# A change to a kernel

A Trainium2 kernel in Tile for eight cores. Each change is traced through the code before it is run; then its result is given, and at the end why.

## The inputs

From the reference program:

~~~python
D_MODEL = 1024
BATCH = 1
SEQ = 512
DEPTH = 1
HEAD_DIM = 64
N_HEADS_MOBA = 8
N_HEADS_DSA = 8
ROT_DIM = HEAD_DIM // 4
ROPE_THETA = 500000.0
MOBA_BLOCK = 256
MOBA_TOPK = 3
MOBA_Q_CHUNK = 16
IDX_HEADS = 8
IDX_DIM = 64
DSA_TOPK_MAX = 256
DSA_Q_CHUNK = 64
N_GROUPS = 4
EXPERTS_PER_GROUP = 8
N_EXPERTS = N_GROUPS * EXPERTS_PER_GROUP
EXPERT_TOPK = 2
D_EXPERT = 512
MOE_ROWS = 256
PLE_DIM = 256
RMS_EPS = 1e-6
A_W = N_HEADS_MOBA * HEAD_DIM
B_W = N_HEADS_DSA * HEAD_DIM
IQ_W = IDX_HEADS * IDX_DIM
IN_SPLITS = (A_W, A_W, A_W, B_W, B_W, B_W, IQ_W, IDX_DIM, IDX_HEADS, D_MODEL, D_MODEL)
IN_COLS = sum(IN_SPLITS)
kernel_name = "hybrid_moba_dsa_hiermoe_ple"
_drawn_inputs = setup_float32
def setup_float32(seed: int = 0) -> dict:
    key = jax.random.key(0)
    ks = jax.random.split(key, 20)
    f32 = jnp.float32
    nrm = lambda k, shape, fan_in: jax.random.normal(k, shape, f32) * (fan_in ** -0.5)
    gain = lambda k: 1.0 + 0.05 * jax.random.normal(k, (DEPTH, D_MODEL), f32)
    return {
        "x": jax.random.normal(ks[0], (BATCH, SEQ, D_MODEL), f32),
        "p": jax.random.normal(ks[1], (DEPTH, BATCH, SEQ, PLE_DIM), f32),
        "g_attn": gain(ks[2]),
        "w_in": nrm(ks[3], (DEPTH, D_MODEL, IN_COLS), D_MODEL),
        "w_br_a": nrm(ks[4], (DEPTH, A_W, D_MODEL), A_W),
        "w_br_b": nrm(ks[5], (DEPTH, B_W, D_MODEL), B_W),
        "w_out": nrm(ks[6], (DEPTH, D_MODEL, D_MODEL), D_MODEL),
        "g_ffn": gain(ks[7]),
        "w_grp": nrm(ks[8], (DEPTH, D_MODEL, N_GROUPS), D_MODEL),
        "b_grp": 0.01 * jax.random.normal(ks[9], (DEPTH, N_GROUPS), f32),
        "w_rt": nrm(ks[10], (DEPTH, D_MODEL, N_EXPERTS), D_MODEL),
        "b_rt": 0.01 * jax.random.normal(ks[11], (DEPTH, N_EXPERTS), f32),
        "w_gate": nrm(ks[12], (DEPTH, N_EXPERTS, D_MODEL, D_EXPERT), D_MODEL),
        "w_up": nrm(ks[13], (DEPTH, N_EXPERTS, D_MODEL, D_EXPERT), D_MODEL),
        "w_down": nrm(ks[14], (DEPTH, N_EXPERTS, D_EXPERT, D_MODEL), D_EXPERT),
        "g_ple": gain(ks[15]),
        "w_ple_gate": nrm(ks[16], (DEPTH, D_MODEL, D_MODEL), D_MODEL),
        "w_ple_proj": nrm(ks[17], (DEPTH, PLE_DIM, D_MODEL), PLE_DIM),
        "g_final": 1.0 + 0.05 * jax.random.normal(ks[18], (D_MODEL,), f32),
    }
def setup_float32(seed=0):
    import zlib
    import numpy as np
    out = dict(_drawn_inputs(seed))
    spreads = {}
    factors = {'b_grp': 11.523, 'b_rt': 4.321, 'g_ple': 6.316}
    for name, (base, spread) in spreads.items():
        noise = np.random.default_rng([zlib.crc32(name.encode()), seed]).standard_normal(out[name].shape)
        drawn = base * np.exp(spread * noise) if base else spread * noise
        out[name] = __import__('jax').numpy.asarray(drawn.astype(out[name].dtype))
    for name, factor in factors.items():
        out[name] = (out[name] * factor).astype(out[name].dtype)
    return out
def setup_inputs():
    return {k: jnp.asarray(v).astype(jnp.bfloat16) for k, v in setup_float32(0).items()}
~~~

## The kernel

This version passes the check below. Parts that the changes do not touch are left out, as marked.

~~~python
from contextlib import ExitStack
import numpy as np
import ml_dtypes
import concourse.bass as bass
from concourse import mybir
F32 = mybir.dt.float32
BF = mybir.dt.bfloat16
U32 = mybir.dt.uint32
I32 = mybir.dt.int32
ALU = mybir.AluOpType
ACT = mybir.ActivationFunctionType
AX = mybir.AxisListType
# ... lines 13 to 15 left out
NEG = -1.0e30
# ... lines 17 to 25 left out
def _constants():
    p = np.arange(128)
    ident = np.eye(128)
    perm = np.zeros((128, 128))
# ... lines 30 to 33 left out
    inv = 1.0 / (500000.0 ** (np.arange(0, 16, 2, dtype=np.float64) / 16.0))
    ang = np.arange(512, dtype=np.float64)[None, :] * inv[:, None]
    cos = np.ones((128, 512))
    sin = np.zeros((128, 512))
    for b in (0, 64):
        cos[b:b + 8] = np.cos(ang)
        cos[b + 8:b + 16] = np.cos(ang)
        sin[b:b + 8] = np.sin(ang)
        sin[b + 8:b + 16] = np.sin(ang)
    tri = np.where(p[None, :] > p[:, None], NEG, 0.0)
    selz = np.zeros((2, 2, 128, 128))
    for kh in range(2):
        for half in range(2):
            for q in range(64):
                selz[kh, half, kh * 64 + q, half * 64 + q] = NEG
    t64 = np.arange(64)
    trilt = np.zeros((128, 128))
    trilt[:64] = (t64[:, None] < (p[None, :] % 64)).astype(np.float64)
    ones = np.zeros((128, 128))
# ... lines 53 to 59 stand in the diff
    pair = (p[:, None] % 64 == p[None, :] % 64).astype(np.float64)
    swap = (p[:, None] == (p[None, :] + 64) % 128).astype(np.float64)
    half1 = np.broadcast_to((p[:, None] >= 64), (128, 1)).astype(np.float64)
    iota32 = np.broadcast_to(np.arange(32)[None, :], (128, 32))
    grpid = np.broadcast_to((np.arange(32) // 8)[None, :], (128, 32))
    fparts = dict(identf=ident, keyidx=keyidx, pidtab=pidtab, pair=pair, swap=swap, half1=half1,
                  iota32=iota32, grpid=grpid)
    def pack(d, dt):
        off, o, arrs = {}, 0, []
        for k, v in d.items():
            off[k] = (o, v.shape[1])
# ... lines 71 to 80 stand in the diff
    V, S, G, T = nc.vector, nc.scalar, nc.gpsimd, nc.tensor
    x_d = ins["x"][0]
    w_in = ins["w_in"][0]
    with tc.sbuf_pool(name="wts", bufs=1) as wp, \
            tc.sbuf_pool(name="rot", bufs=2) as rp, ExitStack() as phase, \
            tc.psum_pool(name="psx", bufs=1) as pxp, tc.psum_pool(name="ps", bufs=7) as pp:
        sb = phase.enter_context(tc.sbuf_pool(name="early", bufs=1))
        def ps(dt=F32, w=512, name="ps"):
            return pp.tile([128, w], dt, name=name, tag="ps")
        gate_on = [None]
        def load(out, in_):
            d = nc.sync.dma_start(out=out, in_=in_)
            if gate_on[0] is not None:
                tc.add_manual_dep(d.ins, gate_on[0].ins.name,
                                  mybir.DependencyInfo(mybir.DependencyClass.Sync, mybir.DependencyReason.DATA),
                                  reason="exchange first")
            return d
        def exchange(dst, src, stay=False, **pat):
            with tc.collective(replica_groups=GROUPS, shared_outs=[dst], sems=1) as cc:
                inc = cc.remote_dma_broadcast_einops(dst, src, remote_sem=cc.sems[0], **pat)
                cc.wait_inc(cc.sems[0], inc, acquire=[dst])
                trig = cc.last_trigger
            if not stay:
                gate_on[0] = trig
        def kp(ap):
            return ap.rearrange("(k p) f -> p k f", p=128)
        spid = nc.sync.partition_id()
# ... lines 108 to 124 stand in the diff
        load(cf[:], cf_dram[:, :])
# ... lines 126 to 132 stand in the diff
            o, w = cb_off[n]
            return cb[:, o:o + w]
        def CF(n):
            o, w = cf_off[n]
            return cf[:, o:o + w]
# ... lines 138 to 144 stand in the diff
        xo = wp.tile([128, 512], BF, name="xo")
        for dh in range(2):
            load(xo[dh * 64:dh * 64 + 64, :], x_d[bass.ds(spid * 64, 64), dh * 512:dh * 512 + 512])
        po = sb.tile([64, 256], BF, name="po")
        load(po[:], ins["p"][0, 0][bass.ds(spid * 64, 64), :])
        wrt = wp.tile([128, 8, 36], BF, name="wrt")
        load(wrt[:, :, 0:4], kp(ins["w_grp"][0]))
        load(wrt[:, :, 4:36], kp(ins["w_rt"][0]))
        brt = wp.tile([128, 36], BF, name="brt")
        load(brt[:, 0:4], ins["b_grp"][0:1, :].to_broadcast([128, 4]))
        load(brt[:, 4:36], ins["b_rt"][0:1, :].to_broadcast([128, 32]))
        gfin = wp.tile([128, 512], BF, name="gfin")
# ... lines 157 to 167 stand in the diff
            wu[e] = wp.tile([128, 8, 512], BF, name=f"wu{e}")
            wd[e] = wp.tile([128, 4, 1024], BF, name=f"wd{e}")
        def load_g(e):
            load(wg[e][:], kp(ins["w_gate"][0, e]))
        def load_u(e):
# ... lines 173 to 179 stand in the diff
        neg1 = wp.tile([128, 1], F32, name="neg1")
        V.memset(neg1[:], -1.0)
        onesf = sb.tile([128, 128], F32, name="onesf")
        V.memset(onesf[:], 1.0)
        def rstd_of(ssq, n, name):
            ms = rp.tile([128, n], F32, name=name + "ms", tag="rms_ms")
            V.tensor_scalar(ms[:], ssq, 1.0 / 1024.0, EPS, ALU.mult, ALU.add)
            r = rp.tile([128, n], F32, name=name + "r", tag="rms_r")
            G.tensor_tensor(r[:], ms[:], half_neg[:, 0:n], ALU.pow)
            return r
        manual = tc.manual_schedule(engines={ENG.DVE, ENG.Activation, ENG.Pool, ENG.PE})
        manual.__enter__()
        hT = sb.tile([128, 8, 512], BF, name="hT")
        ssq4 = sb.tile([128, 4], F32, name="ssq4")
# ... lines 194 to 203 stand in the diff
        def evac_x(j):
            t3 = tps[j][:].rearrange("p (k t) -> p k t", k=8)
            S.activation(hT[:, 0:4, j * 128:(j + 1) * 128], t3[:, 0:4], ACT.Copy)
            V.tensor_copy(hT[:, 4:8, j * 128:(j + 1) * 128], t3[:, 4:8])
# ... lines 208 to 233 stand in the diff
        ms = sb.tile([128, 4], F32, name="ms")
        rc = sb.tile([128, 4], F32, name="rc")
        V.tensor_scalar(ms[:], ssq4[:], 1.0 / 1024.0, EPS, ALU.mult, ALU.add)
        G.tensor_tensor(rc[:], ms[:], half_neg[:, 0:4], ALU.pow)
        dg = sb.tile([128, 4, 128], F32, name="dg")
        for j in range(4):
            G.tensor_scalar(dg[:, j, :], CF("identf"), rc[:, j:j + 1], None, ALU.mult)
        pid64 = sb.tile([128, 1], F32, name="pid64")
        V.tensor_copy(pid64[:], CF("pidtab")[:, bass.ds(vpid, 1)])
        cm = sb.tile([128, 256], F32, name="cm")
        V.tensor_scalar(cm[:], CF("keyidx"), pid64[:, 0:1], NEG, ALU.is_gt, ALU.mult)
        iw = sb.tile([128, 8], F32, name="iw")
        V.tensor_copy(iw[:], iwp[:, 0:8])
        iwa = sb.tile([128, 8], F32, name="iwa")
        V.scalar_tensor_tensor(iwa[:], iw[:], -1.0, iw[:], ALU.mult, ALU.max)
# ... lines 249 to 254 stand in the diff
        krot = ps(F32, 512, "krot")
        T.matmul(krot[:], C("perm"), kzb[:], start=True, stop=True)
        kt1 = rp.tile([128, 512], BF, name="kt1", tag="rope_t1")
        kt2 = rp.tile([128, 512], BF, name="kt2", tag="rope_t2")
        V.tensor_tensor(kt1[:], kzb[:], C("cos"), ALU.mult)
        V.tensor_tensor(kt2[:], krot[:], C("sin"), ALU.mult)
        V.tensor_tensor(ikT[:], kt1[:], kt2[:], ALU.add)
        iqp = ps(F32, 512, "iqp")
        for ct in range(4):
            for k in range(8):
                T.matmul(iqp[:, ct * 64:ct * 64 + 64], wiq[:, k, ct * 128:ct * 128 + 128], hTo[:, k, :],
                         start=(k == 0), stop=(k == 7))
        qzb = rp.tile([128, 256], BF, name="qzb", bufs=1)
        S.activation(qzb[:], iqp[:, 0:256], ACT.Copy)
# ... lines 269 to 275 left out
        qt1 = rp.tile([128, 256], BF, name="qt1", bufs=1)
        qt2 = rp.tile([128, 256], BF, name="qt2", bufs=1)
        def a4(ap):
            return ap.rearrange("p (a b) -> p a b", a=4)
# ... lines 280 to 290 stand in the diff
                r0 = (h % 2) * 64
                for kh in range(2):
                    T.matmul(sp_[kh * 64:kh * 64 + 64, i * 256:(i + 1) * 256],
                             iqT[r0:r0 + 64, (h // 2) * 64:(h // 2) * 64 + 64],
                             ikT[r0:r0 + 64, kh * 256:kh * 256 + 256], start=True, stop=True)
            rl = rlt[b // 2][:, b % 2]
            h = hs_[0]
            S.activation(rl[:, 0, :], sp_[:, 0:256], ACT.Relu, scale=iwa[:, h:h + 1])
# ... lines 299 to 302 left out
        S.activation(rrks[:], rrk[:, 0:256], ACT.Copy)
        scp = ps(F32, 512, "scp")
        n = 0
        for hs_, rl in rls:
            for i, h in enumerate(hs_):
                T.matmul(scp[:, 0:256], dsg[:, h, :], rl[:, i, :], start=(n == 0), stop=(n == 7))
# ... lines 309 to 313 left out
        lst = sb.tile([128, 128], F32, name="lst")
        def rounds(lo, hi):
            for i in range(lo, hi):
                src = score if i == 0 else work
                V.max(lst[:, i * 8:i * 8 + 8], src[:])
                if i < 15:
                    V.match_replace(work[:], lst[:, i * 8:i * 8 + 8], src[:], -2.0e30)
# ... lines 321 to 325 left out
        S.activation(rrow[:], rowp[:], ACT.Copy)
        csr = sb.tile([128, 2, 512], BF, name="csr")
        G.tensor_tensor(csr[:, 0, :], C("cos"), rrow[:], ALU.mult)
        G.tensor_tensor(csr[:, 1, :], C("sin"), rrow[:], ALU.mult)
        qkT = sb.tile([128, 2, 512], BF, name="qkT", tag="xt2")
        qT, kT = qkT[:, 0], qkT[:, 1]
        def proj_rope(c, dst, zscale):
# ... lines 333 to 336 left out
            zb = rp.tile([128, 512], BF, name="zb", tag="rope_zb")
            S.activation(zb[:], zp[:], ACT.Copy, scale=zscale)
            rps = ps(F32, 512, "rps")
            T.matmul(rps[:], C("perm"), zb[:], start=True, stop=True)
            rb = rp.tile([128, 512], BF, name="rb")
            S.activation(rb[:], rps[:], ACT.Copy)
            t1 = rp.tile([128, 512], BF, name="t1", tag="rope_t1")
            t2 = rp.tile([128, 512], BF, name="t2", tag="rope_t2")
            G.tensor_tensor(t1[:], zb[:], csr[:, 0, :], ALU.mult)
            G.tensor_tensor(t2[:], rb[:], csr[:, 1, :], ALU.mult)
            return t1, t2, dst
        def rope_sum(r):
            t1, t2, dst = r
            sp_ = ps(F32, 512, "rsum")
            T.matmul(sp_[:], ident, t1[:], start=True, stop=False)
            T.matmul(sp_[:], ident, t2[:], start=False, stop=True)
            S.activation(dst, sp_[:], ACT.Copy)
# ... lines 354 to 361 left out
        for j in range(4):
            S.activation(vt[:, j, :], vp[:, j * 128:(j + 1) * 128], ACT.Copy, scale=rc[:, j:j + 1])
# ... lines 364 to 367 left out
        PT = sb.tile([128, 2, 4, 512], BF, name="PT", tag="wiq")
        def scores(b, j):
            r0 = b * 64
            w = (j + 1) * 128
            sp_ = ps(F32, 512, "S")
            T.matmul(sp_[:, 0:w], qT[r0:r0 + 64, j * 128:(j + 1) * 128], kT[r0:r0 + 64, 0:w],
                     start=True, stop=False, skip_group_check=True)
            if b == 0:
                T.matmul(sp_[:, w - 128:w], ident, C("tri"), start=False, stop=True, skip_group_check=True)
            return sp_
        def probs(b, j, sp_, nm):
            w = (j + 1) * 128
            P = rp.tile([128, 512], BF, name="P", bufs=4)
            sm = rp.tile([128, 1], F32, name="sm", bufs=4)
            S.activation(P[:, 0:w], sp_[:, 0:w], ACT.Exp, bias=nm[:, 0:1], accum_out=sm[:])
            return P, sm
        def outT(b, j):
            r0 = b * 64
            otp = ps(F32, 512, "otp")
            for kk in range(j + 1):
                T.matmul(otp[r0:r0 + 64, 0:128], vt[:, kk, r0:r0 + 64], PT[:, b, kk, j * 128:(j + 1) * 128],
                         start=(kk == 0), stop=(kk == j))
            S.activation(oTf[r0:r0 + 64, j * 128:(j + 1) * 128], otp[r0:r0 + 64, 0:128], ACT.Copy)
        JS = (3, 2, 1, 0)
        sA = {j: scores(0, j) for j in JS}
        pA = {}
        for j in JS:
            w = (j + 1) * 128
            nm = rp.tile([128, 1], F32, name="nm", bufs=4)
# ... lines 397 to 409 stand in the diff
            gth = gps_[i]
# ... lines 411 to 446 stand in the diff
        V.tensor_copy(mins[:, 128:129], oth[:, 127:128])
        thr = sb.tile([128, 1], F32, name="thr")
        V.tensor_reduce(thr[:], mins[:], AX.X, ALU.max)
# ... lines 450 to 452 left out
        V.tensor_scalar(junk[:, 0, :], lst[:], thr[:, 0:1], None, ALU.is_gt, ALU.add, accum_out=cnt[:, 0:1])
        V.tensor_scalar(junk[:, 1, :], oth[:, 0:128], thr[:, 0:1], None, ALU.is_gt, ALU.add, accum_out=cnt[:, 1:2])
        V.tensor_scalar(junk[:, 2, :], oth[:, 0:128], thr[:, 0:1], None, ALU.is_equal, ALU.add, accum_out=cnt[:, 2:3])
        V.scalar_tensor_tensor(cnt[:, 3:4], cnt[:, 2:3], CF("half1"), cnt[:, 0:1], ALU.mult, ALU.add)
# ... lines 457 to 462 left out
        V.tensor_tensor_scan(cum[:], eq[:], eq[:], 0.0, ALU.add, ALU.bypass)
        V.scalar_tensor_tensor(cum[:], cum[:], need[:, 0:1], eq[:], ALU.is_le, ALU.mult)
        nsel = sb.tile([128, 256], BF, name="nsel")
# ... lines 466 to 474 stand in the diff
            sp_ = sB[j]
            mm = []
            for half in range(2):
# ... lines 478 to 481 left out
            for i, (half, kh, kw) in enumerate(mm):
                T.matmul(sp_[:, kh * 256:kh * 256 + kw], C(f"z{kh}{half}"), msk[:, 2 * j + half, 0:kw],
                         start=False, stop=(i == len(mm) - 1), skip_group_check=True)
# ... lines 485 to 491 stand in the diff
            V.reciprocal(rs[:], sm[:])
            V.tensor_scalar(P[:, 0:w], P[:, 0:w], rs[:, 0:1], None, ALU.mult)
# ... lines 494 to 501 stand in the diff
        exchange(og[:], oT[:], rearrange="R p S f -> S p R f")
        load_d(0)
        load_d(1)
        load_g(2)
        br = [ps(F32, 512, f"br{i}") for i in range(2)]
        mtab = sb.tile([128, 2, 512], BF, name="mtab", tag="xt3")
        mT = sb.tile([128, 8, 64], BF, name="mT")
        mTf = mT[:].rearrange("p a b -> p (a b)")
        for hf in range(2):
            for c in range(hf * 4, hf * 4 + 4):
# ... lines 512 to 515 left out
            cs_ = slice(hf * 256, hf * 256 + 256)
            for i in range(2):
                V.tensor_tensor(mtab[:, i, cs_].rearrange("p (a b) -> p a b", b=64),
                                br[i][:, cs_].rearrange("p (a b) -> p a b", b=64),
                                gts[:, hf * 4:hf * 4 + 4, i, :], ALU.mult)
            V.tensor_tensor(mTf[:, cs_], mtab[:, 0, cs_], mtab[:, 1, cs_], ALU.add)
        x1T = ps(F32, 512, "x1T")
        for k in range(8):
            dh = k // 4
            T.matmul(x1T[:, k * 64:k * 64 + 64], xo[:, (k % 4) * 128:(k % 4) * 128 + 128],
# ... lines 526 to 539 stand in the diff
        wu[3] = sb.tile([128, 8, 512], BF, name="wu3")
        wd[3] = sb.tile([128, 4, 1024], BF, name="wd3")
        wproj = sb.tile([128, 2, 1024], BF, name="wproj")
        wpg = sb.tile([128, 8, 1024], BF, name="wpg")
        def norm_own(src, name):
            sq = rp.tile([128, 512], BF, name=name + "sq", tag="nsq")
            s1 = rp.tile([128, 1], F32, name=name + "s1", tag="ns1")
            S.activation(sq[:], src, ACT.Square, accum_out=s1[:])
            sp2 = ps(F32, 512, name + "s2")
            T.matmul(sp2[:, 0:1], CF("pair"), s1[:], start=True, stop=True)
            return rstd_of(sp2[:, 0:1], 1, name)
        x1Tf = sb.tile([128, 8, 64], F32, name="x1Tf", tag="x1Tf")
        for hf in range(2):
            o_, i_ = x1Tf[:, hf * 4:hf * 4 + 4, :], x1T[:, hf * 256:hf * 256 + 256].rearrange("p (a b) -> p a b", b=64)
            if hf == 0:
                V.tensor_copy(o_, i_)
# ... lines 556 to 572 stand in the diff
        gm = sb.tile([128, 8], F32, name="gm")
        gi_ = sb.tile([128, 8], U32, name="gi_")
        V.max(gm[:], g8[:])
        V.max_index(gi_[:], gm[:], g8[:])
# ... lines 577 to 584 left out
        V.tensor_scalar(ml[:], CF("grpid"), gif[:, 0:1], NEG, ALU.not_equal, ALU.mult)
# ... lines 586 to 599 left out
        V.reciprocal(w12[:, 0:1], den[:])
        V.tensor_tensor(w12[:, 1:2], w12[:, 0:1], e2[:], ALU.mult)
        c1 = sb.tile([128, 32], F32, name="c1")
        V.tensor_scalar(c1[:], CF("iota32"), eif[:, 0:1], w12[:, 0:1], ALU.is_equal, ALU.mult)
        c2 = sb.tile([128, 32], F32, name="c2")
        V.tensor_scalar(c2[:], CF("iota32"), eif[:, 1:2], w12[:, 1:2], ALU.is_equal, ALU.mult)
        V.tensor_tensor(c1[:], c1[:], c2[:], ALU.add)
        cwa = sb.tile([128, 8, 32], F32, name="cwa")
        exchange(cwa[:], c1[:], repeat="R p f -> S p R f")
        load_g(3)
        load_u(3)
        load_d(2)
        load_d(3)
        load(wproj[:], kp(ins["w_ple_proj"][0]))
        load(wpg[:], kp(ins["w_ple_gate"][0]))
# ... lines 615 to 620 left out
        T.matmul(p3, C("trilt")[0:64, :], am[0:64], start=True, stop=False, skip_group_check=True)
        for r in range(7):
            T.matmul(p3[:, r + 1:8, :], C("ones")[0:64, :], am[0:64, r, :].unsqueeze(1).to_broadcast([64, 7 - r, 4]),
                     start=False, stop=(r == 6), skip_group_check=True)
        pm = sb.tile([128, 8, 4], BF, name="pm")
# ... lines 626 to 631 stand in the diff
                eng = V
                eng.tensor_tensor(Sm[:, 2 * q:2 * q + 2].rearrange("p r e s -> p (r e) s"),
                                  C("iota1").unsqueeze(1).to_broadcast([128, 8, CAP]),
                                  pm[:, 2 * q:2 * q + 2].rearrange("p r e -> p (r e)").unsqueeze(2).to_broadcast([128, 8, CAP]),
                                  ALU.is_equal)
            hs = sb.tile([128, 8, 256], BF, name="hs")
            gps = [ps(F32, 512, f"gps{i}") for i in range(4)]
            for r in range(8):
                for j in range(4):
                    for dh in range(2):
                        T.matmul(gps[dh * 2 + j // 2][:, (j % 2) * 256:(j % 2) * 256 + 256],
# ... lines 643 to 654 stand in the diff
                    T.transpose(ctp[:, (pr * 8 + r) * 64:(pr * 8 + r) * 64 + 64],
                                Sm[0:64, r, 2 * pr:2 * pr + 2, :].rearrange("p e s -> p (e s)"), ident[0:64, 0:64])
            CT = sb.tile([128, 2, 8, 64], BF, name="CT")
            csp = ps(F32, 512, "csp")
# ... lines 659 to 665 left out
            def gate_up(e):
                gu = ps(F32, 512, "gu")
                for i, w_ in enumerate((wg, wu)):
                    for f in range(4):
                        o = i * 256 + f * 64
                        for k in range(8):
                            T.matmul(gu[:, o:o + 64], w_[e][:, k, f * 128:(f + 1) * 128], hs[:, k, e * 64:e * 64 + 64],
                                     start=(k == 0), stop=(k == 7))
                th = rp.tile([128, 256], F32, name="th")
                S.activation(th[:], gu[:, 0:256], ACT.Tanh, scale=0.5)
# ... lines 676 to 678 left out
            def down(pr, ch):
                yp = ps(F32, 512, "yp")
                for f in range(4):
                    for i in range(2):
                        T.matmul(yp[i * 64:i * 64 + 64, :], hids[2 * pr + i][:, f, :],
                                 wd[2 * pr + i][:, f, :].rearrange("p (d c) -> p d c", d=2)[:, :, ch * 256:ch * 256 + 256],
                                 start=(f == 0), stop=(f == 3))
                dst = ys[pr][:, ch].rearrange("p d c -> p (d c)")
                if pr == 0:
                    V.tensor_scalar(dst, yp[:], cs[:, pr:pr + 1], None, ALU.mult)
                else:
                    S.activation(dst, yp[:], ACT.Copy, scale=cs[:, pr:pr + 1])
            def scatter(ch):
                for s2 in range(4):
                    op = ps(F32, 512, "op")
                    for u in range(2):
                        for pr in range(2):
                            for dh in range(2):
                                T.matmul(op[dh * 64:dh * 64 + 64, u * 256:u * 256 + 256], CT[:, pr, 2 * s2 + u, :],
                                         ys[pr][:, ch, dh, :], start=(pr == 0), stop=(pr == 1))
                    o2 = op[:].rearrange("p (a b) -> p a b", a=2)
                    if s2 % 2 == 0:
                        V.tensor_copy(send[ch][:, 2 * s2:2 * s2 + 2, :], o2)
                    else:
                        S.activation(send[ch][:, 2 * s2:2 * s2 + 2, :], o2, ACT.Copy)
                exchange(recv[ch][:], send[ch][:], stay=True, rearrange="R p S f -> S p R f")
            gate_up(0)
            S.activation(CT[:].rearrange("p a r t -> p (a r t)"), ctp[:], ACT.Copy)
            c3 = csp[:, 0:4].rearrange("p (a b) -> p a b", b=2)
            for i in range(2):
                V.tensor_copy(cs[i * 64:i * 64 + 64, :], c3[i * 64:i * 64 + 64, :, i])
            gate_up(1)
# ... lines 711 to 729 stand in the diff
        s3 = sb.tile([128, 2], F32, name="s3")
        sq3 = sb.tile([128, 512], BF, name="sq3", tag="sq3")
        s3p = ps(F32, 512, "s3p")
        gple = gcf[:, 1, :].rearrange("p (d j) -> p d j", d=2)
        for ch in range(2):
            xs = xacc[:, ch * 256:ch * 256 + 256]
            for r in range(8):
                T.matmul(xs, ident, recv[ch][:, r, :], start=False, stop=(r == 7), skip_group_check=True)
            V.tensor_copy(x2b[:, ch * 256:ch * 256 + 256], xs)
            S.activation(sq3[:, ch * 256:ch * 256 + 256], xs, ACT.Square, accum_out=s3[:, ch:ch + 1])
            ptp_ = ps(BF, 1024, "pletp")
            for j in range(2):
                T.transpose(ptp_[:, j * 128:(j + 1) * 128], x2b[:, (2 * ch + j) * 128:(2 * ch + j + 1) * 128], ident)
            V.tensor_tensor(h3T[:].rearrange("p (d j) t -> p d j t", d=2)[:, :, 2 * ch:2 * ch + 2, :],
                            ptp_[:, 0:256].rearrange("p (j d t) -> p d j t", j=2, d=2),
                            gple[:, :, 2 * ch:2 * ch + 2].unsqueeze(3).to_broadcast([128, 2, 2, 64]), ALU.mult)
            T.matmul(s3p[:, 0:1], CF("pair"), s3[:, ch:ch + 1], start=(ch == 0), stop=(ch == 1))
            for n_, k in enumerate((2 * ch, 2 * ch + 1, 4 + 2 * ch, 5 + 2 * ch)):
                for dh in range(2):
                    T.matmul(gpp[dh * 64:dh * 64 + 64, :], h3T[:, k, :], wpg[:, k, dh * 512:dh * 512 + 512],
                             start=(ch == 0 and n_ == 0), stop=(ch == 1 and n_ == 3))
# ... lines 751 to 753 left out
        pth = sb.tile([128, 512], F32, name="pth", tag="x1Tf")
        x3 = sb.tile([128, 512], F32, name="x3")
        s4 = sb.tile([128, 2], F32, name="s4")
        s4p = ps(F32, 512, "s4p")
# ... lines 758 to 763 stand in the diff
            T.matmul(s4p[:, 0:1], CF("pair"), s4[:, hf:hf + 1], start=(hf == 0), stop=(hf == 1))
        r4 = rstd_of(s4p[:, 0:1], 1, "n4")
        x3g = sb.tile([128, 512], F32, name="x3g")
        V.tensor_tensor(x3g[:], x3[:], gfin[:], ALU.mult)
        fo = sb.tile([128, 512], BF, name="fo", tag="sq3")
        V.tensor_scalar(fo[:, 0:256], x3g[:, 0:256], r4[:, 0:1], None, ALU.mult)
        S.activation(fo[:, 256:512], x3g[:, 256:512], ACT.Copy, scale=r4[:, 0:1])
        fall = sb.tile([128, 8, 512], BF, name="fall", tag="hall")
        exchange(fall[:], fo[:], stay=True, repeat="R p f -> S p R f")
        o_d = outs[0][0].rearrange("(r t) (d f) -> d t r f", t=64, d=2)
        for dh in range(2):
            (nc.sync if dh == 0 else nc.scalar).dma_start(out=o_d[dh], in_=fall[dh * 64:dh * 64 + 64])
        manual.__exit__(None, None, None)
~~~

## The check

Each version is built for the chip and then run in the instruction-level simulator with its race detector on. The run must end, and the outputs must be finite and agree with the reference within bounds. A version can fail by a data race, a semaphore race, a deadlock, NaN or inf, wrong values, a read of memory that it has not written, or a refusal by the build. The simulator fills memory that was never written with NaN and refuses most reads of bytes that still belong to an earlier tile. Tile gives a tile its slot at its first write; tiles of one tag take their slots in the order in which the code first writes them, while other ready work may be reordered; a deadlock over slots is found when the kernel is built.

## Change 1, to the kernel above

~~~diff
--- before.py
+++ after.py
@@ -53,7 +53,7 @@
     ones[:64] = 1.0
     iota1 = np.broadcast_to(np.arange(1, CAP + 1)[None, :], (128, CAP))
     aparts = dict(ident=ident, perm=perm)
-    parts = dict(cos=cos, sin=sin, tri=tri, z00=selz[0, 0], z01=selz[0, 1], z10=selz[1, 0], z11=selz[1, 1],
+    parts = dict(tri=tri, z00=selz[0, 0], z01=selz[0, 1], z10=selz[1, 0], z11=selz[1, 1],
                  trilt=trilt, ones=ones, iota1=iota1)
     keyidx = (p[:, None] // 64) * 256 + np.arange(256)[None, :] - (p[:, None] % 64)
     pidtab = np.broadcast_to(64.0 * np.arange(8)[None, :], (128, 8))
@@ -71,10 +71,12 @@
             o += v.shape[1]
             arrs.append(np.asarray(v, dtype=np.float32))
         return np.concatenate(arrs, axis=1).astype(dt), off
-    return pack(aparts, ml_dtypes.bfloat16), pack(parts, ml_dtypes.bfloat16), pack(fparts, np.float32)
+    rot = np.concatenate([cos, sin], axis=1)[[*range(16), *range(64, 80)]].astype(ml_dtypes.bfloat16)
+    return rot, pack(aparts, ml_dtypes.bfloat16), pack(parts, ml_dtypes.bfloat16), pack(fparts, np.float32)
 def kernel(tc, ins, outs):
     nc = tc.nc
-    (ca_np, ca_off), (cb_np, cb_off), (cf_np, cf_off) = _constants()
+    rot_np, (ca_np, ca_off), (cb_np, cb_off), (cf_np, cf_off) = _constants()
+    rot_dram = nc.inline_tensor(rot_np, name="constrot")
     ca_dram = nc.inline_tensor(ca_np, name="constid")
     cb_dram = nc.inline_tensor(cb_np, name="constbf")
     cf_dram = nc.inline_tensor(cf_np, name="constf")
@@ -108,17 +110,18 @@
         vpid = nc.vector.partition_id()
         ca = wp.tile([128, ca_np.shape[1]], BF, name="ca")
         load(ca[:], ca_dram[:, :])
-        gbc = sb.tile([128, 1024], BF, name="gbc")
-        load(gbc[:], ins["g_attn"][0:1, :].to_broadcast([128, 1024]))
+        grow1 = sb.tile([1, 1024], BF, name="grow1")
+        load(grow1[:], ins["g_attn"][0:1, :])
         xt = [sb.tile([128, 1024], BF, name=f"xt{j}") for j in range(4)]
         for j in range(4):
             load(xt[j][:], x_d[j * 128:(j + 1) * 128, :])
-        wik = sb.tile([128, 8, 2, 64], BF, name="wik")
-        load(wik[:, :, 0, :], kp(w_in[:, 3584:3648]))
-        wiw = sb.tile([128, 8, 8], BF, name="wiw")
-        load(wiw[:], kp(w_in[:, 3648:3656]))
-        cb = wp.tile([128, cb_np.shape[1]], BF, name="cb")
-        load(cb[:, 0:1024], cb_dram[:, 0:1024])
+        wikw = sb.tile([128, 8, 72], BF, name="wikw")
+        load(wikw[:], kp(w_in[:, 3584:3656]))
+        rot = wp.tile([128, 2, 512], BF, name="rot")
+        G.memset(rot[:, 0, :], 1.0)
+        G.memset(rot[:, 1, :], 0.0)
+        for u in range(2):
+            load(rot[u * 64:u * 64 + 16].rearrange("p a b -> p (a b)"), rot_dram[u * 16:u * 16 + 16, :])
         wiq = sb.tile([128, 8, 512], BF, name="wiq")
         load(wiq[:], kp(w_in[:, 3072:3584]))
         cf = wp.tile([128, cf_np.shape[1]], F32, name="cf")
@@ -126,7 +129,10 @@
         grow = wp.tile([16, 128], BF, name="grow")
         load(grow[0:8, :], ins["g_ffn"][0].rearrange("(k p) -> k p", p=128))
         load(grow[8:16, :], ins["g_ple"][0].rearrange("(k p) -> k p", p=128))
+        cb = wp.tile([128, cb_np.shape[1]], BF, name="cb")
         def C(n):
+            if n in ("cos", "sin"):
+                return rot[:, ("cos", "sin").index(n), :]
             if n in ca_off:
                 o, w = ca_off[n]
                 return ca[:, o:o + w]
@@ -138,7 +144,7 @@
         wq = sb.tile([128, 8, 6, 64], BF, name="wq")
         for i in (1, 4, 0, 3, 2, 5):
             load(wq[:, :, (0, 2, 4, 1, 3, 5)[i], :], kp(w_in[:, bass.ds(spid * 64 + i * 512, 64)]))
-        load(cb[:, 1024:], cb_dram[:, 1024:])
+        load(cb[:], cb_dram[:, :])
         wga = sb.tile([128, 8, 2, 128], BF, name="wga")
         for i in range(2):
             load(wga[:, :, i, :], kp(w_in[:, bass.ds(spid * 128 + 3656 + i * 1024, 128)]))
@@ -157,11 +163,13 @@
         for dh in range(2):
             load(gfin[dh * 64:dh * 64 + 64, :],
                  ins["g_final"][dh * 512:dh * 512 + 512].unsqueeze(0).to_broadcast([64, 512]))
+        gfr = wp.tile([128, 512], BF, name="gfr")
+        for dh in range(2):
+            load(gfr[dh * 64:dh * 64 + 64, :],
+                 ins["g_ffn"][0:1, dh * 512:dh * 512 + 512].to_broadcast([64, 512]))
         wbr = sb.tile([128, 8, 1024], BF, name="wbr")
         load(wbr[0:64], ins["w_br_a"][0].rearrange("(r p) f -> p r f", p=64))
         load(wbr[64:128], ins["w_br_b"][0].rearrange("(r p) f -> p r f", p=64))
-        wout = sb.tile([128, 8, 1024], BF, name="wout")
-        load(wout[:], kp(ins["w_out"][0]))
         wg, wu, wd = [None] * 4, [None] * 4, [None] * 4
         for e in range(3):
             wg[e] = wp.tile([128, 8, 512], BF, name=f"wg{e}")
@@ -173,7 +181,6 @@
             load(wu[e][:], kp(ins["w_up"][0, e]))
         def load_d(e):
             load(wd[e][:], kp(ins["w_down"][0, e]))
-        load_g(0)
         ident = C("ident")
         half_neg = wp.tile([128, 8], F32, name="half_neg")
         V.memset(half_neg[:], -0.5)
@@ -194,10 +201,21 @@
         def square(j):
             sq = rp.tile([128, 1024], BF, name="sq", bufs=1)
             S.activation(sq[:], xt[j][:], ACT.Square, accum_out=ssq4[:, j:j + 1])
+        onesb = sb.tile([1, 128], BF, name="onesb")
+        V.memset(onesb[:], 1.0)
+        gbc = sb.tile([128, 1024], BF, name="gbc")
+        for i in range(2):
+            gb = ps(F32, 512, "gb")
+            T.matmul(gb[:], onesb[:], grow1[:, i * 512:i * 512 + 512], start=True, stop=True)
+            if i == 0:
+                S.activation(gbc[:, 0:512], gb[:], ACT.Copy)
+            else:
+                V.tensor_copy(gbc[:, 512:1024], gb[:])
+        xga = sb.tile([128, 8, 1024], BF, name="xga", tag="wout")
         xgs, tps = [None] * 4, [None] * 4
         def scale_x(j):
-            xgs[j] = rp.tile([128, 1024], BF, name="xg", tag="xg", bufs=3)
-            V.tensor_tensor(xgs[j][:], xt[j][:], gbc[:], ALU.mult)
+            xgs[j] = xga[:, j, :]
+            V.tensor_tensor(xgs[j], xt[j][:], gbc[:], ALU.mult)
             tps[j] = ps(BF, 1024, f"xtp{j}")
             for k in range(8):
                 T.transpose(tps[j][:, k * 128:(k + 1) * 128], xgs[j][:, k * 128:(k + 1) * 128], ident)
@@ -208,26 +226,32 @@
         scale_x(0)
         square(0)
         scale_x(1)
+        scale_x(2)
         evac_x(0)
+        scale_x(3)
         square(1)
-        scale_x(2)
         evac_x(1)
-        scale_x(3)
         evac_x(2)
         evac_x(3)
         square(2)
         square(3)
         hTo = sb.tile([128, 8, 64], BF, name="hTo")
         V.tensor_copy(hTo[:], hT[:, :, bass.ds(vpid * 64, 64)])
-        G.tensor_copy(wik[:, :, 1, :], wik[:, :, 0, :])
+        wout = sb.tile([128, 8, 1024], BF, name="wout", tag="wout")
+        load(wout[:], kp(ins["w_out"][0]))
+        load_g(0)
+        load_u(0)
+        wik = sb.tile([128, 8, 2, 64], BF, name="wik")
+        G.tensor_copy(wik[:, :, 0, :], wikw[:, :, 0:64])
+        G.tensor_copy(wik[:, :, 1, :], wikw[:, :, 0:64])
+        iwp = ps(F32, 512, "iwp")
+        for u in range(2):
+            for k in range(8):
+                T.matmul(iwp[u * 64:u * 64 + 64, 0:8], hTo[:, k, :], wikw[:, k, 64:72], start=(k == 0), stop=(k == 7))
         ikp = ps(F32, 512, "ikp")
         for k in range(8):
             T.matmul(ikp[:], wik[:, k].rearrange("p a b -> p (a b)"), hT[:, k, :],
                      start=(k == 0), stop=(k == 7))
-        iwp = ps(F32, 512, "iwp")
-        for u in range(2):
-            for k in range(8):
-                T.matmul(iwp[u * 64:u * 64 + 64, 0:8], hTo[:, k, :], wiw[:, k, :], start=(k == 0), stop=(k == 7))
         cso = sb.tile([128, 2, 64], BF, name="cso")
         V.tensor_copy(cso[:, 0, :], C("cos")[:, bass.ds(vpid * 64, 64)])
         V.tensor_copy(cso[:, 1, :], C("sin")[:, bass.ds(vpid * 64, 64)])
@@ -249,6 +273,10 @@
         sgn = sb.tile([128, 8], F32, name="sgn")
         V.tensor_scalar(sgn[:], iw[:], 0.0, 2.0, ALU.is_ge, ALU.mult)
         V.tensor_scalar(sgn[:], sgn[:], -1.0, None, ALU.add)
+        dsg = sb.tile([128, 8, 128], BF, name="dsg", tag="gbc")
+        for h in range(8):
+            V.tensor_scalar(dsg[:, h, :], ident, sgn[:, h:h + 1], None, ALU.mult)
+        rlt = [sb.tile([128, 2, 2, 256], BF, name=f"rlt{i}", tag=f"xt{2 * i + 1}") for i in range(2)]
         ikT = sb.tile([128, 512], BF, name="ikT")
         kzb = rp.tile([128, 512], BF, name="kzb", tag="rope_zb")
         S.activation(kzb[:], ikp[:], ACT.Copy)
@@ -280,11 +308,7 @@
         V.tensor_tensor(a4(qt1[:]), a4(qzb[:]), cso[:, 0, :].unsqueeze(1).to_broadcast([128, 4, 64]), ALU.mult)
         V.tensor_tensor(a4(qt2[:]), a4(qrot[:, 0:256]), cso[:, 1, :].unsqueeze(1).to_broadcast([128, 4, 64]), ALU.mult)
         V.tensor_tensor(iqT[:], qt1[:], qt2[:], ALU.add)
-        dsg = sb.tile([128, 8, 128], BF, name="dsg", tag="gbc")
-        for h in range(8):
-            V.tensor_scalar(dsg[:, h, :], ident, sgn[:, h:h + 1], None, ALU.mult)
         rls = []
-        rlt = [sb.tile([128, 2, 2, 256], BF, name=f"rlt{i}", tag=f"xt{2 * i + 1}") for i in range(2)]
         for b, hs_ in enumerate(((0, 2), (1, 3), (4, 6), (5, 7))):
             sp_ = ps(F32, 512, "sidx")
             for i, h in enumerate(hs_):
@@ -397,13 +421,15 @@
             V.tensor_reduce(nm[:], sA[j][:, 0:w], AX.X, ALU.max, negate=True)
             pA[j] = probs(0, j, sA[j], nm)
         rounds(13, 16)
+        oth = ps(F32, 512, "oth")
+        T.matmul(oth[:, 0:128], CF("swap"), lst[:], start=True, stop=True)
         gat = sb.tile([128, 8, 2, 64], BF, name="gat", tag="xt0")
         gps_ = []
         for i in range(2):
             gp = ps(F32, 512, "gp")
             for k in range(8):
                 T.matmul(gp[:], wga[:, k, i, :], hT[:, k, :], start=(k == 0), stop=(k == 7))
-            gth = rp.tile([128, 512], F32, name="gth", tag="xg", bufs=3)
+            gth = rp.tile([128, 512], F32, name="gth")
             S.activation(gth[:], gp[:], ACT.Copy)
             gps_.append(gth)
         for i in range(2):
@@ -411,36 +437,6 @@
             G.tensor_tensor(gth[:], gth[:], rrow[:], ALU.mult)
             S.activation(gth[:], gth[:], ACT.Tanh, scale=0.5)
             G.tensor_scalar(gat[:, :, i, :], gth[:].rearrange("p (a b) -> p a b", b=64), 0.5, 0.5, ALU.mult, ALU.add)
-        oth = ps(F32, 512, "oth")
-        T.matmul(oth[:, 0:128], CF("swap"), lst[:], start=True, stop=True)
-        for j in JS:
-            w = (j + 1) * 128
-            P, sm = pA[j]
-            rs = rp.tile([128, 1], F32, name="rs", bufs=4)
-            G.tensor_tensor(rs[:], sm[:], neg1[:], ALU.pow)
-            G.tensor_scalar(P[:, 0:w], P[:, 0:w], rs[:, 0:1], None, ALU.mult)
-            tp = ps(BF, 1024, "ptp")
-            for kk in range(j + 1):
-                T.transpose(tp[:, kk * 128:(kk + 1) * 128], P[:, kk * 128:(kk + 1) * 128], ident)
-            S.activation(PT[:, 0, 0:j + 1, j * 128:(j + 1) * 128],
-                         tp[:, 0:w].rearrange("p (k q) -> p k q", q=128), ACT.Copy)
-        for j in JS:
-            outT(0, j)
-        gts = sb.tile([128, 8, 2, 64], BF, name="gts", tag="xt1")
-        exchange(gts[:].rearrange("p r i f -> p r (i f)"), gat[:].rearrange("p r i f -> p r (i f)"), stay=True,
-                 rearrange="R p S f -> S p R f")
-        ppt = ps(BF, 1024, "ppt")
-        for k in range(2):
-            T.transpose(ppt[:, k * 64:k * 64 + 64], po[:, k * 128:(k + 1) * 128], ident[0:64, 0:64])
-        poT = wp.tile([128, 2, 64], BF, name="poT")
-        S.activation(poT[:], ppt[:, 0:128].rearrange("p (a b) -> p a b", a=2), ACT.Copy)
-        gtp = ps(BF, 1024, "gtp")
-        T.transpose(gtp[:, 0:16], grow[:], ident[0:16, 0:16])
-        gcf = wp.tile([128, 2, 8], F32, name="gcf")
-        S.activation(gcf[:], gtp[:, 0:16].rearrange("p (a b) -> p a b", a=2), ACT.Copy)
-        wrg = wp.tile([128, 8, 36], F32, name="wrg")
-        G.tensor_tensor(wrg[:], wrt[:], gcf[:, 0, :].unsqueeze(2).to_broadcast([128, 8, 36]), ALU.mult)
-        sB = {j: scores(1, j) for j in JS}
         mins = sb.tile([128, 129], F32, name="mins")
         V.tensor_tensor(mins[:, 0:127], lst[:, 0:127], oth[:, 126::-1], ALU.min)
         V.tensor_copy(mins[:, 127:128], lst[:, 127:128])
@@ -466,9 +462,36 @@
         V.scalar_tensor_tensor(nsel[:], score[:], thr[:, 0:1], cum[:], ALU.is_le, ALU.subtract)
         msk = sb.tile([128, 8, 256], BF, name="msk")
         exchange(msk[:], nsel[:], repeat="R p f -> S p R f")
-        load_u(0)
         load_g(1)
         load_u(1)
+        gts = sb.tile([128, 8, 2, 64], BF, name="gts", tag="xt1")
+        exchange(gts[:].rearrange("p r i f -> p r (i f)"), gat[:].rearrange("p r i f -> p r (i f)"), stay=True,
+                 rearrange="R p S f -> S p R f")
+        for j in JS:
+            w = (j + 1) * 128
+            P, sm = pA[j]
+            rs = rp.tile([128, 1], F32, name="rs", bufs=4)
+            V.reciprocal(rs[:], sm[:])
+            V.tensor_scalar(P[:, 0:w], P[:, 0:w], rs[:, 0:1], None, ALU.mult)
+            tp = ps(BF, 1024, "ptp")
+            for kk in range(j + 1):
+                T.transpose(tp[:, kk * 128:(kk + 1) * 128], P[:, kk * 128:(kk + 1) * 128], ident)
+            S.activation(PT[:, 0, 0:j + 1, j * 128:(j + 1) * 128],
+                         tp[:, 0:w].rearrange("p (k q) -> p k q", q=128), ACT.Copy)
+        for j in JS:
+            outT(0, j)
+        ppt = ps(BF, 1024, "ppt")
+        for k in range(2):
+            T.transpose(ppt[:, k * 64:k * 64 + 64], po[:, k * 128:(k + 1) * 128], ident[0:64, 0:64])
+        poT = wp.tile([128, 2, 64], BF, name="poT")
+        S.activation(poT[:], ppt[:, 0:128].rearrange("p (a b) -> p a b", a=2), ACT.Copy)
+        gtp = ps(BF, 1024, "gtp")
+        T.transpose(gtp[:, 0:16], grow[:], ident[0:16, 0:16])
+        gcf = wp.tile([128, 2, 8], F32, name="gcf")
+        S.activation(gcf[:], gtp[:, 0:16].rearrange("p (a b) -> p a b", a=2), ACT.Copy)
+        wrg = wp.tile([128, 8, 36], F32, name="wrg")
+        G.tensor_tensor(wrg[:], wrt[:], gcf[:, 0, :].unsqueeze(2).to_broadcast([128, 8, 36]), ALU.mult)
+        sB = {j: scores(1, j) for j in JS}
         pB = {}
         for j in JS:
             w = (j + 1) * 128
@@ -485,7 +508,8 @@
             nm = rp.tile([128, 1], F32, name="nm", bufs=4)
             V.tensor_reduce(nm[:], sp_[:, 0:w], AX.X, ALU.max, negate=True)
             pB[j] = probs(1, j, sp_, nm)
-        for n_, j in enumerate(JS):
+        tps_ = {}
+        for j in JS:
             w = (j + 1) * 128
             P, sm = pB[j]
             rs = rp.tile([128, 1], F32, name="rs", bufs=4)
@@ -494,8 +518,14 @@
             tp = ps(BF, 1024, "ptp")
             for kk in range(j + 1):
                 T.transpose(tp[:, kk * 128:(kk + 1) * 128], P[:, kk * 128:(kk + 1) * 128], ident)
-            V.tensor_copy(PT[:, 1, 0:j + 1, j * 128:(j + 1) * 128],
-                          tp[:, 0:w].rearrange("p (k q) -> p k q", q=128))
+            tps_[j] = tp
+        for j in JS:
+            w = (j + 1) * 128
+            dst, src = PT[:, 1, 0:j + 1, j * 128:(j + 1) * 128], tps_[j][:, 0:w].rearrange("p (k q) -> p k q", q=128)
+            if j % 2 == 0:
+                V.tensor_copy(dst, src)
+            else:
+                S.activation(dst, src, ACT.Copy)
         for j in JS:
             outT(1, j)
         og = sb.tile([128, 8, 64], BF, name="og")
@@ -526,14 +556,15 @@
                      ident[:, dh * 64:dh * 64 + 64], start=(k == 0), stop=False, skip_group_check=True)
         xacc = pxp.tile([128, 512], F32, name="xacc")
         T.matmul(xacc[:], ident, xo[:], start=True, stop=False, skip_group_check=True)
-        for c in range(8):
-            for k in range(8):
-                T.matmul(x1T[:, k * 64:k * 64 + 64], wout[:, c, k * 128:(k + 1) * 128], mT[:, c, :],
-                         start=False, stop=(c == 7), skip_group_check=True)
-        for c in range(8):
-            for dh in range(2):
-                T.matmul(xacc[dh * 64:dh * 64 + 64, :], mT[:, c, :], wout[:, c, dh * 512:dh * 512 + 512],
-                         start=False, stop=(c == 7), skip_group_check=True)
+        for ch in range(2):
+            for c in range(ch * 4, ch * 4 + 4):
+                for k in range(8):
+                    T.matmul(x1T[:, k * 64:k * 64 + 64], wout[:, c, k * 128:(k + 1) * 128], mT[:, c, :],
+                             start=False, stop=(c == 7), skip_group_check=True)
+            for c in range(ch * 4, ch * 4 + 4):
+                for dh in range(2):
+                    T.matmul(xacc[dh * 64:dh * 64 + 64, :], mT[:, c, :], wout[:, c, dh * 512:dh * 512 + 512],
+                             start=False, stop=(c == 7), skip_group_check=True)
         phase.close()
         sb = phase.enter_context(tc.sbuf_pool(name="late", bufs=1, reuse_waits="tile"))
         wg[3] = sb.tile([128, 8, 512], BF, name="wg3")
@@ -556,17 +587,17 @@
             else:
                 S.activation(o_, i_, ACT.Copy)
         r2 = norm_own(xacc[:], "n2")
-        xn2 = sb.tile([128, 512], BF, name="xn2", tag="xn2")
-        V.tensor_scalar(xn2[:], xacc[:], r2[:, 0:1], None, ALU.mult)
-        hall = sb.tile([128, 8, 512], BF, name="hall", tag="hall")
-        exchange(hall[:], xn2[:], repeat="R p f -> S p R f")
-        load_u(2)
         lgp = ps(F32, 512, "lgp")
         for u in range(2):
             for k in range(8):
                 T.matmul(lgp[u * 64:u * 64 + 64, 0:36], x1Tf[:, k, :], wrg[:, k, :], start=(k == 0), stop=(k == 7))
         lg = sb.tile([128, 36], F32, name="lg")
         V.scalar_tensor_tensor(lg[:], lgp[:, 0:36], r2[:, 0:1], brt[:], ALU.mult, ALU.add)
+        xn2 = sb.tile([128, 512], BF, name="xn2", tag="xn2")
+        V.scalar_tensor_tensor(xn2[:], xacc[:], r2[:, 0:1], gfr[:], ALU.mult, ALU.mult)
+        hall = sb.tile([128, 8, 512], BF, name="hall", tag="hall")
+        exchange(hall[:], xn2[:], repeat="R p f -> S p R f")
+        load_u(2)
         g8 = sb.tile([128, 8], F32, name="g8")
         V.memset(g8[:], NEG)
         V.tensor_copy(g8[:, 0:4], lg[:, 0:4])
@@ -626,6 +657,14 @@
         V.scalar_tensor_tensor(pm[:], p3, 1.0, am[:], ALU.add, ALU.mult)
         send = [sb.tile([128, 8, 256], BF, name=f"send{i}") for i in range(2)]
         recv = [sb.tile([128, 8, 256], BF, name=f"recv{i}") for i in range(2)]
+        ppo = sb.tile([128, 512], F32, name="ppo")
+        def ple_proj():
+            ppj = ps(F32, 512, "ppj")
+            for k in range(2):
+                for dh in range(2):
+                    T.matmul(ppj[dh * 64:dh * 64 + 64, :], poT[:, k, :], wproj[:, k, dh * 512:dh * 512 + 512],
+                             start=(k == 0), stop=(k == 1))
+            S.activation(ppo[:], ppj[:], ACT.Copy, scale=0.5)
         def moe_pass():
             Sm = sb.tile([128, 8, 4, CAP], BF, name="Sm")
             for q in range(4):
@@ -643,12 +682,12 @@
                                  hall[dh * 64:dh * 64 + 64, r, j * 128:(j + 1) * 128],
                                  Sm[dh * 64:dh * 64 + 64, r].rearrange("p e s -> p (e s)"),
                                  start=(r == 0 and j % 2 == 0), stop=(r == 7), skip_group_check=True)
-            for k in range(8):
-                src = gps[k // 2][:, (k % 2) * 256:(k % 2) * 256 + 256]
-                if k % 2 == 0:
-                    V.tensor_scalar(hs[:, k, :], src, gcf[:, 0, k:k + 1], None, ALU.mult)
+            for b in range(4):
+                dst = hs[:, 2 * b:2 * b + 2, :].rearrange("p a b -> p (a b)")
+                if b % 2 == 0:
+                    V.tensor_copy(dst, gps[b][:])
                 else:
-                    S.activation(hs[:, k, :], src, ACT.Copy, scale=gcf[:, 0, k:k + 1])
+                    S.activation(dst, gps[b][:], ACT.Copy)
             ctp = ps(BF, 1024, "ctp")
             for pr in range(2):
                 for r in range(8):
@@ -711,19 +750,13 @@
             gate_up(2)
             down(0, 0)
             gate_up(3)
+            down(0, 1)
             down(1, 0)
-            down(0, 1)
+            down(1, 1)
+            ple_proj()
             scatter(0)
-            down(1, 1)
             scatter(1)
         moe_pass()
-        ppj = ps(F32, 512, "ppj")
-        for k in range(2):
-            for dh in range(2):
-                T.matmul(ppj[dh * 64:dh * 64 + 64, :], poT[:, k, :], wproj[:, k, dh * 512:dh * 512 + 512],
-                         start=(k == 0), stop=(k == 1))
-        ppo = sb.tile([128, 512], F32, name="ppo")
-        S.activation(ppo[:], ppj[:], ACT.Copy, scale=0.5)
         x2b = sb.tile([128, 512], BF, name="x2b", tag="xn2")
         h3T = sb.tile([128, 8, 64], BF, name="h3T")
         gpp = ps(F32, 512, "gpp")
@@ -758,6 +791,8 @@
         for hf in range(2):
             cs_ = slice(hf * 256, hf * 256 + 256)
             S.activation(pth[:, cs_], gpp[:, cs_], ACT.Tanh, scale=r3h[:, 0:1])
+        for hf in range(2):
+            cs_ = slice(hf * 256, hf * 256 + 256)
             V.scalar_tensor_tensor(x3[:, cs_], pth[:, cs_], 1.0, ppo[:, cs_], ALU.add, ALU.mult)
             V.tensor_tensor(x3[:, cs_], x3[:, cs_], xacc[:, cs_], ALU.add)
             S.activation(sq3[:, cs_], x3[:, cs_], ACT.Square, accum_out=s4[:, hf:hf + 1])
~~~

### Trace

1. The diff, in order:
   - `cos`, `sin` leave `parts`. New `rot_np` and DRAM tensor `constrot`; SBUF tile `rot`.
   - `gbc` DMA becomes `grow1` [1,1024]; `wik` and `wiw` loads become one `wikw` [128,8,72].
   - `cb` moves and is loaded whole; `C` gains a branch.
   - New `gfr`; the `wout`, `load_g(0)`, `load_u(0)` loads move.
   - `gbc` built by matmul through two `gb` banks; `xga` under tag `wout` replaces the `xg` buffers; `scale_x` order changes.
   - `wik` copied by Pool from `wikw`; `iwp` before `ikp`.
   - `dsg` and `rlt` move up; `oth` moves up; `gth` gets its own tag.
   - Branch A softmax, `gts` exchange, `ppt`/`gtp`/`wrg` and `sB` move after the `msk` exchange; Pool pow becomes `V.reciprocal`.
   - Branch B evacuation splits into two loops through `tps_`.
   - `wout` matmuls interleave by half; `xn2` takes the gain and moves; `hs` evacuation drops the gain.
   - `ple_proj`, `down` and `scatter` reorder; the last tanh loop splits.

2. Rotary table. `[[*range(16), *range(64, 80)]]` takes 32 rows of a 128 x 1024 array. Load u=0 puts rows 0..15 on partitions 0..15; u=1 puts rows 16..31, originally 64..79, on partitions 64..79. Columns 0..511 are cosine, 512..1023 sine, matching `rot[:, 0]` and `rot[:, 1]` after `"p a b -> p (a b)"`. The constants set only rows b..b+15; all others are cos 1 and sin 0, which the two `G.memset` lines give. Does the DMA land before the memset? Both write `rot`, so Tile records the write-after-write and orders them. Pool writes SBUF only, which is legal. The values equal the old ones.

3. The `cb` load. `C` closes over `cb`, created before any call; `ident` comes from `ca_off`. `cb_off` is computed from the reduced `parts`, so `tri`, `z..`, `trilt`, `ones`, `iota1` keep consistent offsets. `load(cb[:], cb_dram[:, :])` covers all columns, and first use is `tri` in `scores`. Closed.

4. `wikw`. The seven 512-wide splits end at 3584; 64 key columns then 8 head weights follow, so 3584:3656 is 72 columns. `wikw[:, :, 0:64]` feeds both halves of `wik`, and `wikw[:, k, 64:72]` is the old `wiw`. No printed line still reads `wiw`. `ikp` waits for the Pool copies; `iwp` waits only for `hTo` and the DMA.

5. `gbc` by PE: `T.matmul(gb[:], onesb[:], grow1[...])` has K=1, M=128, N=512, one full bank. Each output is 1.0 times a bf16 value, exact in fp32 and on return to bf16. ACT fills 0:512 and DVE 512:1024, so all of `gbc` is written before `scale_x(0)`. `onesb` is filled by `V.memset` first. The output is fp32 in PSUM, legal for TensorE.

6. Could the early PSUM order block? The pool has 7 slots. Two `gb`, then `xtp0`, `xtp1`, `xtp2` and `xtp3` make six even with nothing freed. `evac_x(0)` stands after `scale_x(2)` in DVE order, and it needs only `xtp0` transposes, which PE issues earlier. `iwp` takes the seventh and `ikp` reuses one released by `gb`. No cycle.

7. `xga` and `wout` share a one-slot tag, both 128 x 8 x 1024 bf16, 16384 bytes per partition. `scale_x(j)` for j = 0..3 writes rows 0..3 and PE reads exactly those; rows 4..7 are never read. `wout` is first written by its load after all the `scale_x` lines. Its wait is on the transposes of j=3, none of which needs `wout`. Loads `load_g(0)` and `load_u(0)` behind it have consumers much later. No loop closes.

8. `dsg` takes tag `gbc`. The last reader of `gbc` is `scale_x(3)`'s DVE multiply, earlier on the same engine. `rlt0`, `rlt1` take `xt1`, `xt3`; first writes remain the Relu activations, after `square(1)` and `square(3)` on ACT. `gts` follows `rlt0` in `xt1`; `rlt0` is consumed by the `scp` matmuls, well before the thresholds that precede the `gts` exchange. `mtab` in `xt3` comes later still.

9. `gth` no longer shares a tag. The pool default is `bufs=2`, and two tiles, i=0 and i=1, are live together in `gps_`. Two slots suffice; the second loop only rewrites in place.

10. Moved exchanges. Now `msk` is sent before `gts`, in the same order on all cores. Could the first wait for something behind the second? `msk` needs `nsel`, which needs `score`, `thr`, `cum`, all DVE work with `oth` from PE, and `oth` is now issued before the `gp` matmuls. Pool's preceding `gat` work needs `rrow` and the ACT tanh, neither dependent on `msk`. `gts` needs `gat`, finished earlier. `gate_on` is moved only by `msk`, so `load_g(1)` and `load_u(1)` wait on its trigger as intended. Each exchange has its own `cc.sems[0]` and acquires its destination.

11. Branch A after the mask. `V.reciprocal(rs, sm)` with positive `sm` replaces pow by -1; DVE `tensor_scalar` in place on `P` keeps element positions. `P` and `sm` have 4 buffers, filled by `pA`; `pB`'s four take them after the A transposes, which stand earlier in PE order. PSUM: `oth` releases as DVE reads; four `ptp` are evacuated by ACT, then `otp`, `ppt`, `gtp`, then four `sB`. `sA` banks were freed by `probs`. No holder waits on a later tile.

12. Branch B: `tps_` holds four `ptp` at once. At j=0 the four `sB` banks have been read by `probs` already, on ACT in order. Four held of seven. Then j=3,1 go to ACT and j=2,0 to DVE, in separate banks; all of `PT[:, 1]` that `outT(1, j)` reads, blocks 0..j, is written. Bank-sharing suspicion is settled by each `ptp` being its own tile.

13. `x1T` and `xacc`: the `ch` loop gives c 0..3 then 4..7, each once, `stop` at c=7. Both groups started earlier, in distinct banks, and no new `start` clears a bit.

14. Gain. `xacc` partition dh*64+t holds columns dh*512+c; `gfr` is loaded with just that split. `V.scalar_tensor_tensor(xn2[:], xacc[:], ...)` has one PSUM input, legal under the Trainium skill's PSUM page. In `hs`, k = dh*4+j lands in bank dh*2+j//2 = k//2, column (k%2)*256, so bank b covers k = 2b, 2b+1. Last trip b=3 gives 6:8. The gain is applied once; the router uses `x1Tf` with `wrg`, still scaled by `gcf`. Only bf16 rounding moves.

15. MoE tail. All `gate_up` calls precede the reads of `hids`. `down(1,1)` now precedes both scatters; `ys[pr][:, ch]` is filled before each. `ple_proj` needs `poT`, written earlier, and `wproj`, loaded after the `cwa` exchange; no later exchange gates it. `ppo` is written before the `x3` line. Splitting the tanh loop leaves `pth` complete before use.

16. Space. `grow1` adds 2048 bytes, `gfr` 1024, `wikw` over `wiw` about 1024, `onesb` 256; `xg` to `gth` gives back 2048, and `rot` balances `cb`. Net is near 2.3 KiB, and the total cannot be formed because several tile declarations are left out. No refusal follows.

17. Weighing: no printed line produces a fault. The riskiest new access is the `wout` DMA into bytes that `xga` held; it is ordered by the shared tag and first-write order, after the transposes. The remaining doubt is unseen space. A pass is the forecast.

Verdict before the run: it passes the check (chance of passing: 82 in 100).

### Result

The version passed the check.

## Why change 1 passed

A near version deadlocked:

~~~text
concourse.bass_interp.DeadlockException: Deadlock detected!
Tile xga_203 (needed by I-204, InstTensorTensor from kernel.py::222) is waiting for a slot of tag 'wout' of pool 'early' (bufs=1); all of that tag's slots are held by wout_171.
If the tiles on a line above must be live at the same time, raise bufs= for their tag or give some of them another tag.
Core 0, ins I-206, InstMatmult from kernel.py::225 deadlocked waiting for instruction I-204, InstTensorTensor from kernel.py::222 to complete in instruction I-206
Core 0, ins I-207, InstMatmult from kernel.py::225 deadlocked waiting for instruction I-204, InstTensorTensor from kernel.py::222 to complete in instruction I-207
[cut]
~~~

From that version to this one:

~~~diff
--- before.py
+++ after.py
@@ -171,6 +171,4 @@
         load(wbr[0:64], ins["w_br_a"][0].rearrange("(r p) f -> p r f", p=64))
         load(wbr[64:128], ins["w_br_b"][0].rearrange("(r p) f -> p r f", p=64))
-        wout = sb.tile([128, 8, 1024], BF, name="wout", tag="wout")
-        load(wout[:], kp(ins["w_out"][0]))
         wg, wu, wd = [None] * 4, [None] * 4, [None] * 4
         for e in range(3):
@@ -184,6 +182,4 @@
         def load_d(e):
             load(wd[e][:], kp(ins["w_down"][0, e]))
-        load_g(0)
-        load_u(0)
         ident = C("ident")
         half_neg = wp.tile([128, 8], F32, name="half_neg")
@@ -242,4 +238,8 @@
         hTo = sb.tile([128, 8, 64], BF, name="hTo")
         V.tensor_copy(hTo[:], hT[:, :, bass.ds(vpid * 64, 64)])
+        wout = sb.tile([128, 8, 1024], BF, name="wout", tag="wout")
+        load(wout[:], kp(ins["w_out"][0]))
+        load_g(0)
+        load_u(0)
         wik = sb.tile([128, 8, 2, 64], BF, name="wik")
         G.tensor_copy(wik[:, :, 0, :], wikw[:, :, 0:64])
~~~

The riskiest place is the single `early` slot of tag `wout`, which `xga` and `wout` now share. Tile gives the slot at the first write, in the order in which the code writes the tag.

In this version the `scale_x` multiplies write `xga` first. `load(wout[:], kp(ins["w_out"][0]))` stands after the last `scale_x` and the `hTo` copy. `xga` is last read by the transposes inside `scale_x`, and none of those needs `wout`. The load therefore waits for the slot's release and then proceeds.

The near version has `wout = sb.tile(..., tag="wout")` and its load up by the `wbr` loads, before `xga` is written. Its message names this: `xga_203`, needed by I-204, waits because the slot is held by `wout_171`. The held tile cannot be released, since its readers, the `x1T` and `xacc` matmuls, need `mT`. That depends on the attention work, which needs `hT`, built from `xga`'s transposes.

The moved load is what breaks the cycle. The rule (slot at first write, `bufs=1`) comes from the check's text and the message. By the check's text, a deadlock over slots is found when the kernel is built. `load_g(0)` and `load_u(0)` also moved, but the printed lines of the message name neither.

On a chip. No chip run of this version is shown, and a pass in the simulator leaves that open.

The trace in hindsight. Step 7 decided it: `wout` "is first written by its load after all the `scale_x` lines", and the load waits on transposes that do not need `wout`. Its 16384 bytes recount correctly.

Step 15 is false: "All `gate_up` calls precede the reads of `hids`". `down(0, 0)` stands between `gate_up(2)` and `gate_up(3)`, and reads `hids[0]` and `hids[1]`. The order stays sound, because `down(0, 0)` comes after `gate_up(0)` and `gate_up(1)`, and `down(1, 0)` comes after `gate_up(3)`.

Step 10's "moved only by `msk`" is right only of the two exchanges that the step weighs, `msk` and `gts`; the `og`, `hall` and `cwa` exchanges also move `gate_on`.

Steps 3, 11 and 15 lean partly on left-out lines. The pass settles step 16's open space total in the builder.

To carry over. When a change puts two tiles under one tag with `bufs=1`, check that the tile written first has all its readers independent of the tile written later, and place the later tile's load after the earlier tile's writes.
